# Forward pass of a 256-token network with several mixing branches

A Trainium2 kernel in Tile, and a series of changes to it. Each change is traced through the code, then its result is given.

Weights stream through `wp` in the fixed sequence of the list `order`, and each is split into a high and a low float32r part that `mm`, `mm1` or `gemm_nat` multiplies with a likewise split activation. The large products accumulate in the four banks of `psg`, while small products and transposes use four slots of tag `s` in `pss`. Attention, delta-rule, recurrent and pooling work is written as Python generators that `spawn` and `Lane` interleave with the weight stream, and counters such as `hq_ok` and `a_ok` hold a generator until another has issued its part. Tile orders an access after the conflicting accesses traced before it, and hands a slot of a tag to the next tile at that tile's first write. `VG` (`HV` and `HG`) takes over the slot of tag `P0a`, and `YH` that of `BH`.

## The inputs

The reference program's inputs, by name, type and shape:

~~~text
x: float32 [1, 256, 2048]
mem: float32 [1, 256, 2048]
norm_mix: float32 [1, 2048]
w_in: float32 [1, 2048, 12560]
dn_conv: float32 [1, 4, 3072]
dn_a_log: float32 [1, 8]
dn_dt_bias: float32 [1, 8]
dn_norm: float32 [1, 128]
swa_sinks: float32 [1, 8]
w_br_dn: float32 [1, 1024, 2048]
w_br_swa: float32 [1, 512, 2048]
w_br_sb: float32 [1, 512, 2048]
w_o: float32 [1, 2048, 2048]
norm_xattn: float32 [1, 2048]
norm_mem: float32 [1, 2048]
w_xq: float32 [1, 2048, 512]
w_xkv: float32 [1, 2048, 1024]
w_xo: float32 [1, 512, 2048]
norm_ffn: float32 [1, 2048]
w_up: float32 [1, 2048, 8192]
ffn_conv: float32 [1, 3, 8192]
w_down: float32 [1, 4096, 2048]
norm_final: float32 [2048]
w_in_2: float32 [1, 2048, 5120]
pool_w_2: float32 [1, 4, 256, 256]
pool_b_2: float32 [1, 4, 256]
pool_scale_2: float32 [1, 1024]
lb_logits_2: float32 [2, 1024]
hgrn_norm_w_2: float32 [1, 1024]
w_out_2: float32 [1, 2048, 2048]
norm_mix_pre_2: float32 [1, 2048]
norm_mix_post_2: float32 [1, 2048]
norm_mlp_pre_2: float32 [1, 2048]
norm_mlp_post_2: float32 [1, 2048]
w_mlp_in_2: float32 [1, 2048, 8192]
w_mlp_out_2: float32 [1, 8192, 2048]
~~~

## The kernel

This version passes the check below. Parts that the changes do not touch are left out, as marked.

~~~python
import math
from contextlib import ExitStack
import numpy as np
import concourse.bass as bass
from concourse import mybir
from concourse._compat import with_exitstack
F32 = mybir.dt.float32
F32R = mybir.dt.float32r
I32 = mybir.dt.int32
U32 = mybir.dt.uint32
AF = mybir.ActivationFunctionType
ALU = mybir.AluOpType
AX = mybir.AxisListType
T = 256
D = 2048
EPS = 1e-6
NEG = -1e30
DLEV = (2, 4, 8, 16, 32, 64)
HLEV = (1, 2, 4, 8, 16, 32, 64)
def _consts():
    p = np.arange(128)[:, None]
    f = np.arange(128)[None, :]
# ... lines 23 to 51 left out
_COFF, _CARR = _consts()
_VECS = [
# ... lines 54 to 59 left out
_VOFF = {}
# ... lines 61 to 64 left out
_VN = -(-_n // 16) * 16
FIRST = {"w_swa": 4, "w_o": 2, "w_mi": 4}
def _first(n):
    return [(t, k) for k in range(12) for t in range(n)] + [(t, k) for t in range(n) for k in range(12, 16)]
@with_exitstack
def tile_kernel(ctx, tc, a, out, dbg=None):
    nc = tc.nc
    V, S, G, PE = nc.vector, nc.scalar, nc.gpsimd, nc.tensor
    PSUM = bass.MemoryType.PSUM
    ctx.enter_context(tc.manual_schedule())
    cp = ctx.enter_context(tc.tile_pool(name="cp", bufs=1))
    wp = ctx.enter_context(tc.tile_pool(name="wp", bufs=3))
    tp = ctx.enter_context(tc.tile_pool(name="tp", bufs=2))
    psg = ctx.enter_context(tc.tile_pool(name="psg", bufs=4, space=PSUM))
    pss = ctx.enter_context(tc.tile_pool(name="pss", bufs=4, space=PSUM))
    cst = [cp.tile([128, _CARR[0].shape[1]], F32, name="cst0"), None, None]
    vec = cp.tile([128, _VN], F32, name="vec")
    def C(k):
        g, o, n = _COFF[k]
        return cst[g][:, o:o + n]
    def W(k):
        o, n = _VOFF[k]
        return vec[:, o:o + n]
    class Operand:
        def __init__(self, *octets):
            self.octets = octets
            self.ok = [False] * (8 * len(octets))
# ... lines 92 to 97 left out
    def octet(pool, name, tag=None):
        return pool.tile([128, 8, 2, T], F32R, name=name, tag=tag or name)
    P0 = (octet(cp, "P0a"), octet(cp, "P0b"))
    P1 = (octet(cp, "P1a"), octet(cp, "P1b"))
    def cs(c):
        return slice(128 * c, 128 * c + 128)
    LOGEXP = "natural_log_exp_and_others"
# ... lines 105 to 113 left out
    def act(o, i, f, **kw):
        table(f)
        return S.activation(o, i, f, **kw)
    def bc(ap, shape):
        return ap.to_broadcast(shape)
    def dump(name, ap):
        if dbg is not None and name in dbg:
            nc.sync.dma_start(dbg[name], ap)
    active = []
    def spawn(gen, wait=1):
        active.append([gen, wait])
    def slot(n=1):
        for _ in range(n):
# ... lines 127 to 134 left out
        def __init__(self):
            self.todo, self.busy = [], False
        def add(self, gen):
            self.todo.append(gen)
            if not self.busy:
                self.busy = True
                spawn(self.go())
        def go(self):
            while self.todo:
                yield from self.todo.pop(0)
            self.busy = False
    def until(done):
        n = 0
        while not done():
            slot()
            n += 1
            assert n < 5000
    def drain():
        until(lambda: not active)
    order = []
    def plan(name, first, n):
        order.extend((name, first + i) for i in range(n))
    plan("w_swa", 0, 12)
    plan("w_dn", 0, 64)
    plan("w_sbv", 0, 8)
    plan("w_sbqk", 0, 16)
    for d in range(4):
        plan("w_gate", 24 * d, 24)
        plan("w_br", 8 * d, 8)
    plan("w_o", 0, 32)
    plan("w_xq", 0, 8)
    plan("w_xk", 0, 8)
    plan("w_xv", 0, 8)
    plan("w_xo", 0, 8)
    plan("w_up", 0, 128)
    plan("w_down", 0, 64)
    plan("w_fq", 0, 16)
    plan("w_i", 0, 16)
    plan("w_fq", 16, 16)
    plan("w_g", 0, 16)
    plan("w_u", 0, 16)
    plan("w_out", 0, 2)
    plan("w_pool", 0, 2)
    plan("w_out", 2, 30)
    for q in range(4):
        plan("w_mi", 32 * q, 32)
        plan("w_mo", 32 * q, 32)
    NW = len(order)
    raws, splits = {}, {}
    st = {"load": 0, "split": 0, "next": 0}
    LOOK = 3
    def load():
# ... lines 187 to 189 left out
        r = wp.tile([128, 2, 8, 128], F32, name="wr", tag="wr", bufs=LOOK)
# ... lines 191 to 202 left out
    def split_hi():
# ... lines 204 to 208 left out
        h = wp.tile([128, 8, 128], F32R, name="wh", tag="wh", bufs=3)
        l = wp.tile([128, 8, 128], F32R, name="wl", tag="wl", bufs=3)
# ... lines 211 to 221 left out
    def split_now():
        w = split_hi()
        split_lo(w, 0)
        split_lo(w, 1)
    def mm(o, h, l, A, start, stop):
        both = A.rearrange("p a t -> p (a t)")
        if stop:
            PE.matmul(o[:, T:2 * T], l, A[:, 0], start=False, stop=False)
            PE.matmul(o, h, both, start=False, stop=True)
        else:
            PE.matmul(o, h, both, start=start, stop=False)
            PE.matmul(o[:, T:2 * T], l, A[:, 0], start=False, stop=False)
    def mm1(o, h, l, A, start, stop):
        PE.matmul(o, l, A[:, 0], start=start, stop=False)
        PE.matmul(o, h, A[:, 1], start=False, stop=False)
        PE.matmul(o, h, A[:, 0], start=False, stop=stop)
    banks = {"open": 0}
    def bank(name="pg"):
        until(lambda: banks["open"] < 4)
        banks["open"] += 1
        return psg.tile([128, 2 * T], F32, name=name, tag="g")
    def free(p):
        banks["open"] -= 1
    class Chunk:
# ... lines 246 to 261 left out
    def wait_for(A, k):
        until(lambda: A.ok[k])
    def gemm(A, nchunk=2, K0=0, o=None, first=True, last=True, ks=range(8), mm=mm):
        o = bank() if o is None else o
        o = o[:, 0:T] if mm is mm1 else o
        for c in range(nchunk):
            w = Chunk()
            for k in ks:
                kk = K0 + 8 * c + k
                wait_for(A, kk)
                mm(o, w.h[:, k], w.l[:, k], A[kk], first and c == 0 and k == ks[0],
                   last and c == nchunk - 1 and k == ks[-1])
                w.block()
        return o
    def gemm_first(A, n, then):
        ps = [bank() for _ in range(n)]
        for i, (t, k) in enumerate(_first(n)):
# ... lines 279 to 283 left out
            if k == 15:
                then(t, ps[t])
    def gemm_nat(A, cs_=range(8)):
        ps = []
        for c in cs_:
            w = Chunk()
            hv = w.h.rearrange("p (k n) c -> p k (n c)", k=2)
            lv = w.l.rearrange("p (k n) c -> p k (n c)", k=2)
            for t in range(2):
                if c == cs_[0]:
                    ps.append(bank("pn"))
                for k in range(2):
                    kk = 2 * c + k
                    wait_for(A, kk)
                    s, e = (c == cs_[0] and k == 0), (c == cs_[-1] and k == 1)
                    PE.matmul(ps[t], A[kk][:, 0, cs(t)], hv[:, k], start=s, stop=False)
                    PE.matmul(ps[t], A[kk][:, 1, cs(t)], hv[:, k], start=False, stop=False)
                    PE.matmul(ps[t], A[kk][:, 0, cs(t)], lv[:, k], start=False, stop=e)
                    w.block(2)
        return ps
# ... lines 304 to 322 left out
    def hi_lo(o):
        return (o[:, 0], o[:, 1]) if len(o.shape) == 3 else (o[:, :, 0], o[:, :, 1])
    def split(A, k, x, g=None):
        oh, ol = hi_lo(A[k])
        if g is None:
            S.activation(oh, x, AF.Copy)
        else:
            S.activation(oh, x, AF.Copy, scale=g)
        yield 2
        if g is None:
            V.tensor_sub(ol, x, oh.bitcast(F32))
        else:
            V.scalar_tensor_tensor(ol, x, g, oh.bitcast(F32), op0=ALU.mult, op1=ALU.subtract)
        for n in range(k.start, k.stop) if isinstance(k, slice) else (k,):
            A.ok[n] = True
    def run(g):
        for _ in g:
            pass
    def col_sums(o, x):
        for c in range(2):
            PE.matmul(o[:, c:c + 1], x[:, cs(c)], ones[:, 0:1], start=True, stop=True)
    class Norm:
        def __init__(self):
            self.R = tp.tile([128, T], F32, name="R", tag="R")
            self.rc = tp.tile([128, 2], F32, name="rc", tag="rc")
            self.ok = False
    def spread(r):
        dg = tp.tile([128, 2, 128], F32, name="dg", tag="dg", bufs=1)
        V.tensor_tensor(dg, bc(ident.unsqueeze(1), [128, 2, 128]),
                        bc(r.unsqueeze(2), [128, 2, 128]), op=ALU.mult)
        return dg
    def spread_mm(dg):
        ps = pss.tile([128, 512], F32, name="pr", tag="s")
        PE.matmul(ps[:, 0:T], ones, dg.rearrange("p a b -> p (a b)"), start=True, stop=True)
        return ps[:, 0:T]
    def rsqrt_tiles():
        return (tp.tile([128, 2], F32, name=n, tag=n) for n in ("nx", "nt"))
    def norm_gen(N, Sq, lag=10):
# ... lines 361 to 363 left out
        ps = pss.tile([128, 512], F32, name="pr", tag="s")
# ... lines 365 to 376 left out
    class Squares:
        def __init__(self, apart=False):
            self.S = tp.tile([128, 2, T], F32, name="Sq", tag="S")
            self.q, self.seen, self.done, self.last = self.S, 0, False, 13 if apart else 15
        def add(self, x, scale=1.0):
            i = self.seen
            self.seen += 1
            if i % 2 == 0 and i:
                self.q = tp.tile([128, 2, T], F32, name="q", tag="q")
            S.activation(self.q[:, i % 2], x, AF.Square, scale=scale)
            if i % 2 and i <= self.last:
                q = self.q
                yield 3
                yield from self.take(q, i == self.last)
# ... lines 391 to 399 left out
    wpool = swa_scope.enter_context(tc.tile_pool(name="swa", bufs=1, side="right"))
    SWkv = wpool.tile([128, 2, T], F32, name="SWkv")
    SWq = wpool.tile([128, 4, T], F32, name="SWq")
    startup = ExitStack()
    xp = startup.enter_context(tc.tile_pool(name="xp", bufs=1, side="right"))
    xg = xp.tile([128, 16 + 2 * T], F32, name="xg")
    xs = [xg[:, 16:].rearrange("p (k t) -> p k t", k=2)]
    xs += [xp.tile([128, 2, T], F32, name=f"x{j}") for j in range(1, 8)]
    abr = xp.tile([128, 256], F32, name="abr")
    def load_x(j):
        nc.sync.dma_start(xs[j], a["x"][:, 2 * j:2 * j + 2])
# ... lines 411 to 422 left out
    abw = xp.tile([128, 16, 32], F32R, name="abw")
# ... lines 424 to 427 left out
    pab = pss.tile([128, 512], F32, name="pab", tag="s")
    def take_x(j):
        gens = [split(Ax, k, xs[j][:, k % 2], xg[:, k:k + 1]) for k in (2 * j, 2 * j + 1)]
        for n in range(3):
            for g in gens:
                next(g, None)
# ... lines 434 to 441 left out
    def ab_mm(kk):
        PE.matmul(pab[0:32], abw[:, kk], Ax[kk].rearrange("p a t -> p (a t)"), start=(kk == 0),
                  stop=(kk == 15))
    def sw_gen(dst, p):
        yield from evac(dst, p, Nx, G)
        sw_ok[0] += 1
# ... lines 448 to 473 left out
    ap_ = ac.enter_context(tc.tile_pool(name="ap", bufs=1))
    def col16(name):
        return ap_.tile([128, 8, 2], F32, name=name)
    cst[1] = ap_.tile([128, _CARR[1].shape[1]], F32, name="cst1")
    nc.scalar.dma_start(cst[1], a["cst1"])
    abT = ap_.tile([32, T], F32, name="abT")
    beta, ngc, eg, neg, kd = (col16(n) for n in ("beta", "ngc", "eg", "neg", "kd"))
    gcT = ap_.tile([16, 128], F32, name="gcT")
    xab, eab, uab, gab = (col16(n) for n in ("xa", "xe", "xu", "xg"))
    ea = ap_.tile([128, 8], F32, name="ea")
    def ab_gen():
# ... lines 485 to 491 left out
        ps = pss.tile([128, 512], F32, name="pt", tag="s")
        for c in range(2):
            PE.transpose(ps[:, 32 * c:32 * c + 32], abT[:, cs(c)], ident[0:32, 0:32])
        abt = tp.tile([128, 2, 128], F32, name="dg", tag="dg", bufs=1)[:, :, 0:32]
# ... lines 496 to 520 left out
        ps = pss.tile([128, 512], F32, name="pt", tag="s")
# ... lines 522 to 530 left out
        ps = pss.tile([128, 512], F32, name="pt", tag="s")
# ... lines 532 to 535 left out
        yield 2
    lane0, lane1 = Lane(), Lane()
    lane0.add(ab_gen())
    startup.close()
    vS = wpool.tile([128, 2, 128], F32, name="vS")
    slope = [2.0 ** -(h + 1) for h in range(8)]
    Ay = Operand(*P1)
    def swa_v():
        while sw_ok[0] < 2:
            yield 1
        yield 8
        ps = pss.tile([128, 512], F32, name="pt", tag="s")
        for c in range(2):
            PE.transpose(ps[:, cs(c)], SWkv[:, 1, cs(c)], ident)
        S.copy(vS.rearrange("p a b -> p (a b)"), ps[:, 0:T])
        yield 4
    def swa_gen(j):
        while sw_ok[0] < 3 + j:
            yield 1
        sink = W("swa_sinks")
        hs = (j, j + 4)
        sc = wpool.tile([128, 2, 384], F32, name="sc", tag="sc")
        halves = [slice(64 * x, 64 * x + 64) for x in range(2)]
        yield 6
        pcs = [pss.tile([128, 512], F32, name="psc", tag="s") for _ in range(2)]
        for x, o in enumerate(halves):
            PE.matmul(pcs[x][:, 0:128], SWq[o, j, 0:128], SWkv[o, 0, 0:128], start=True, stop=True)
        for x, o in enumerate(halves):
            PE.matmul(pcs[x][:, 128:384], SWq[o, j, 128:256], SWkv[o, 0, :], start=True, stop=True)
        for x in range(2):
# ... lines 566 to 568 left out
        mx, nm, es, sm = (wpool.tile([128, 2, 2], F32, name=n, tag=n) for n in ("mx", "nm", "es", "sm"))
# ... lines 570 to 582 left out
        for x in range(2):
            act(sc[:, x, 0:128], sc[:, x, 0:128], AF.Exp, bias=nm[:, x, 0:1], scale=0.125,
                accum_out=sm[:, x, 0:1])
            act(sc[:, x, 128:384], sc[:, x, 128:384], AF.Exp, bias=nm[:, x, 1:2], scale=0.125,
                accum_out=sm[:, x, 1:2])
            yield 3
# ... lines 589 to 591 left out
        for x in range(2):
            V.tensor_scalar(sc[:, x, 0:128], sc[:, x, 0:128], sm[:, x, 0:1], None, op0=ALU.mult)
            V.tensor_scalar(sc[:, x, 128:384], sc[:, x, 128:384], sm[:, x, 1:2], None, op0=ALU.mult)
        yield 14
        pT = wpool.tile([128, 2, 384], F32, name="pT", tag="pT")
        for x in range(2):
            ps = pss.tile([128, 512], F32, name="pt", tag="s")
            for b in range(3):
                PE.transpose(ps[:, cs(b)], sc[:, x, cs(b)], ident)
            S.copy(pT[:, x], ps[:, 0:384])
            yield 3
        yield 3
        ps = pss.tile([128, 512], F32, name="po", tag="s")
        for x, o in enumerate(halves):
            PE.matmul(ps[o, 0:128], vS[:, 0, o], pT[:, x, 0:128], start=True, stop=True)
        for x, o in enumerate(halves):
            PE.matmul(ps[o, 128:256], vS[:, 0, o], pT[:, x, 128:256], start=True, stop=False)
        for x, o in enumerate(halves):
            PE.matmul(ps[o, 128:256], vS[:, 1, o], pT[:, x, 256:384], start=False, stop=True)
        yield 1
        yield from split(Ay, 8 + j, ps[:, 0:T])
    lane1.add(swa_v())
    for j in range(4):
        lane1.add(swa_gen(j))
    for t in range(FIRST["w_swa"], 6):
        spawn(sw_gen(SWq[:, t - 2], gemm(Ax)))
    dpool = ac.enter_context(tc.tile_pool(name="dn", bufs=1))
    rawp = []
    for i in range(2):
        r = dpool.tile([128, T + 3], F32, name=f"craw{i}")
        G.memset(r[:, 0:3], 0.0)
        rawp.append(r)
    cvw = W("dn_conv").rearrange("p (t w) -> p t w", w=4)
    dkw = 128.0 ** -0.5
    X1 = dpool.tile([128, 4, 128], F32, name="X1")
    G.memset(X1, 0.0)
    onesr = dpool.tile([16, 128], F32R, name="onesr")
    V.tensor_copy(onesr, ones[0:16])
    def grp(name, tag=None):
        return dpool.tile([128, 4, 128], F32, name=name, tag=tag or name)
    def flip(src):
        ps = pss.tile([128, 4, 128], F32, name="pz", tag="s")
        for u in range(4):
            PE.transpose(ps[:, u], src(u), ident)
        return ps
    def unit(QK, base, u):
        return QK[:, base + u // 2, cs(u % 2)]
    class Delta:
        def __init__(self, g):
            self.g, self.ok, self.gc, self.conv = g, [False, False], None, 0
            self.r = dpool.tile([128, 8], F32, name=f"lr{g}")
        def start(self):
            self.QK = dpool.tile([128, 6, T], F32, name="QK", tag="QK", bufs=2)
            self.z = dpool.tile([128, 2, T], F32, name="z", tag="z", bufs=3)
        def prepare(self):
# ... lines 647 to 650 left out
            kn = self.kn = dpool.tile([128, 4, 128], F32, name="kn", tag="kn", bufs=2)
            junk = dpool.tile([128, 128], F32, name="junk", tag="junk")
            x, t = (dpool.tile([128, 8], F32, name=n) for n in (f"lx{g}", f"lt{g}"))
# ... lines 654 to 670 left out
    def decays(g):
        gr = dpool.tile([16, 4, 128], F32, name="gr", tag="LT")
        gh, gl = (dpool.tile([16, 512], F32R, name=n, tag=m) for n, m in (("gh", "qkT"), ("gl", "Z")))
# ... lines 674 to 679 left out
    def delta_gen(d, then):
        while not d.ok[1]:
            yield 1
        g, QK, kn, r = d.g, d.QK, d.kn, d.r
        us = slice(4 * g, 4 * g + 4)
        def cols(t):
            return t.rearrange("p z c -> p (z c)")[:, us]
        vn, knT = grp("vn"), grp("knT")
        S.copy(knT, flip(lambda u: kn[:, u]))
        gh, gl = d.gc
        yield 5
        dT, dm = grp("dT"), grp("dm")
        psd = pss.tile([128, 4, 128], F32, name="pd", tag="s")
        pd2 = psd.rearrange("p a b -> p (a b)")
# ... lines 694 to 696 left out
        V.tensor_scalar(dT, dT, 0.0, None, op0=ALU.min)
        S.copy(vn, flip(lambda u: unit(QK, 4, u)))
        yield 2
        pqk = pss.tile([128, 4, 128], F32, name="pqk", tag="s")
        for u in range(4):
            PE.matmul(pqk[:, u], knT[:, u], unit(QK, 2, u), start=True, stop=True)
        yield 2
        act(dT, dT, AF.Exp)
        qkT = grp("qkT")
        S.copy(qkT, pqk)
        rq, rqe = (dpool.tile([128, 4], F32, name=n) for n in (f"rq{g}", f"rqe{g}"))
        V.tensor_scalar(rq, r[:, 4:8], dkw, None, op0=ALU.mult)
        V.tensor_mul(rqe, rq, cols(eg))
        G.tensor_tensor(dm, dT, bc(C("triu").unsqueeze(1), [128, 4, 128]), op=ALU.mult)
        LT = grp("LT")
        Xc, Zc = (dpool.tile([128, 4, 32], F32, name=n, tag=n) for n in ("Xc", "Zc"))
        quads = [slice(b, b + 32) for b in range(0, 128, 32)]
        pkk = pss.tile([128, 4, 128], F32, name="pkk", tag="s")
        for u in range(4):
            PE.matmul(pkk[:, u], knT[:, u], knT[:, u], start=True, stop=True)
        for u in range(4):
            V.scalar_tensor_tensor(LT[:, u], pkk[:, u], cols(beta)[:, u:u + 1], dT[:, u],
                                   op0=ALU.mult, op1=ALU.mult)
        for b in quads:
            V.tensor_tensor(Zc[b], LT[b, :, b], bc(C("m1t")[b].unsqueeze(1), [32, 4, 32]), op=ALU.mult)
        V.tensor_tensor(Zc, Zc, bc(C("i32").unsqueeze(1), [128, 4, 32]), op=ALU.add)
        V.transpose(Xc.rearrange("p a b -> p (a b)"), Zc.rearrange("p a b -> p (a b)"))
        yield 10
        for h in DLEV[:4]:
            def left(b, u):
                return Xc[b, u].rearrange("p (n two h) -> p n two h", two=2, h=h)[:, :, 0, :]
            Y = dpool.tile([128, 4, 16], F32, name="Y", tag="Y")
            py = pss.tile([128, 4, 16], F32, name="py", tag="s")
            for u in range(4):
                for b in quads:
                    PE.matmul(py[b, u], LT[b, u, b], left(b, u), start=True, stop=True)
            V.tensor_tensor(Y, py, bc(C(f"dl{h}").unsqueeze(1), [128, 4, 16]), op=ALU.mult)
            if h > 2:
                V.transpose(Zc.rearrange("p a b -> p (a b)"), Xc.rearrange("p a b -> p (a b)"))
            else:
                V.tensor_tensor(qkT, qkT, dm, op=ALU.mult)
                yield 3
            yield 6
            py = pss.tile([128, 4, 16], F32, name="py", tag="s")
            for u in range(4):
                for b in quads:
# ... lines 743 to 747 left out
        py = pss.tile([128, 4, 32], F32, name="py", tag="s")
        pairs = ((quads[0], quads[1]), (quads[2], quads[3]))
        for u in range(4):
            for lo, hi in pairs:
                PE.matmul(py[hi, u], LT[lo, u, hi], Xc[lo, u], start=True, stop=True)
        Y = dpool.tile([128, 4, 32], F32, name="Y2", tag="Y2")
        for lo, hi in pairs:
# ... lines 755 to 758 left out
        py = pss.tile([128, 4, 32], F32, name="py", tag="s")
# ... lines 760 to 765 left out
        Z = grp("Z")
        lo, hi = slice(0, 64), slice(64, 128)
        py = pss.tile([128, 4, 64], F32, name="py", tag="s")
        for u in range(4):
            PE.matmul(py[hi, u], LT[lo, u, hi], X1[lo, u, lo], start=True, stop=True)
        Y = dpool.tile([128, 4, 64], F32, name="Y3", tag="Y3")
# ... lines 772 to 774 left out
        py = pss.tile([128, 4, 64], F32, name="py", tag="s")
# ... lines 776 to 778 left out
        yield 6
        S.copy(Z, flip(lambda u: X1[:, u]))
        kdc, St, vp, oi = (dpool.tile([128, 2, 128], F32, name=n, tag=n) for n in ("kdc", "St", "vp", "oi"))
        vnew, o = grp("vnew", tag="dm"), grp("o", tag="dT")
        for hh in range(2):
            V.tensor_scalar(kdc[:, hh], kn[:, 2 * hh], cols(kd)[:, 2 * hh:2 * hh + 1], None, op0=ALU.mult)
        yield 4
        def solve(c, rhs):
            ps = pss.tile([128, 2, 128], F32, name="pu", tag="s")
# ... lines 788 to 794 left out
        ps = pss.tile([128, 2, 128], F32, name="pS", tag="s")
        for hh in range(2):
            PE.matmul(ps[:, hh], kdc[:, hh], vnew[:, 2 * hh], start=True, stop=True)
        S.copy(St, ps)
        yield 4
        ps = pss.tile([128, 2, 128], F32, name="pS", tag="s")
        for hh in range(2):
            PE.matmul(ps[:, hh], knT[:, 2 * hh + 1], St[:, hh], start=True, stop=True)
# ... lines 803 to 806 left out
        po = pss.tile([128, 2, 128], F32, name="po", tag="s")
        for hh in range(2):
            PE.matmul(po[:, hh], qkT[:, 2 * hh], vnew[:, 2 * hh], start=True, stop=True)
        for hh in range(2):
            S.activation(o[:, 2 * hh], po[:, hh], AF.Copy, scale=rq[:, 2 * hh:2 * hh + 1])
        yield 3
        solve(1, [vp[:, 0], vp[:, 1]])
        po = pss.tile([128, 2, 128], F32, name="po", tag="s")
        for hh in range(2):
            PE.matmul(po[:, hh], unit(QK, 2, 2 * hh + 1), St[:, hh], start=True, stop=True)
        for hh in range(2):
            S.activation(oi[:, hh], po[:, hh], AF.Copy, scale=rqe[:, 2 * hh + 1:2 * hh + 2])
        yield 4
        po = pss.tile([128, 2, 128], F32, name="po", tag="s")
        for hh in range(2):
            PE.matmul(po[:, hh], qkT[:, 2 * hh + 1], vnew[:, 2 * hh + 1], start=True, stop=True)
        for hh in range(2):
            u = 2 * hh + 1
# ... lines 825 to 827 left out
        ss, x, t = (dpool.tile([128, 4], F32, name=f"{n}{g}") for n in ("ss", "sx", "st"))
# ... lines 829 to 840 left out
        y = dpool.tile([128, 2, T], F32, name="y", tag="y")
# ... lines 842 to 858 left out
    def z_gen(d, i, p):
        yield from evac(d.z[:, i], p, Nx, G)
        d.conv += 1
# ... lines 862 to 888 left out
    spool = ac.enter_context(tc.tile_pool(name="sb", bufs=1, side="right"))
    SBk = spool.tile([128, 4, T], F32, name="SBk")
    SBv = spool.tile([128, 4, T], F32, name="SBv")
    SBq = spool.tile([128, 4, T], F32, name="SBq")
    sb_ok = [0]
    def sb_gen(hd):
        while sb_ok[0] <= hd:
            yield 1
        q, k = SBq[:, hd], SBk[:, hd]
        zm = spool.tile([128, 384], F32, name="zm", tag="zm", bufs=2)
        lt = spool.tile([128, 384], F32, name="lt", tag="lt", bufs=2)
        ps = pss.tile([128, 512], F32, name="pz", tag="s")
# ... lines 901 to 905 left out
        S.activation(lt, zm, AF.Abs)
        act(lt, lt, AF.Exp, scale=-1.0)
        act(lt, lt, AF.Ln, bias=1.0)
        yield 7
        V.scalar_tensor_tensor(lt, zm, 0.0, lt, op0=ALU.max, op1=ALU.add)
        yield 10
        ps = pss.tile([128, 512], F32, name="pz", tag="s")
        PE.matmul(ps[:, 0:128], C("tril"), lt[:, 0:128], start=True, stop=True)
        PE.matmul(ps[:, 128:256], C("tril"), lt[:, 128:256], start=True, stop=False)
# ... lines 915 to 921 left out
        ps = pss.tile([128, 512], F32, name="pz", tag="s")
# ... lines 923 to 927 left out
    def sbv_gen(pn):
        for t in range(2):
            S.activation(SBv[:, :, cs(t)], pn[t].rearrange("p (n c) -> p n c", n=4), AF.Copy,
                         scale=Nx.rc[:, t:t + 1])
            free(pn[t])
            yield 2
    def sbk_gen(hd, p):
        yield from evac(SBk[:, hd], p, Nx, G)
        sb_ok[0] += 1
# ... lines 937 to 943 left out
    def ch(g):
        return slice(512 * g, 512 * g + 512)
    def gate_gen(o, ps):
        for t in range(2):
            act(o[t], ps[t], AF.Sigmoid, scale=Nx.rc[:, t:t + 1])
            free(ps[t])
            yield 2
    def gate(o):
        spawn(gate_gen(o, gemm_nat(Ax)))
        return o
    g0 = gate([tp.tile([128, 512], F32, name="g3", tag="g3") for _ in range(2)])
# ... lines 955 to 957 left out
    xc = ctx.enter_context(tc.tile_pool(name="xc", bufs=1))
    X = xc.tile([128, 16, T], F32, name="X")
    MT = mc.enter_context(tc.tile_pool(name="mt", bufs=1)).tile([128, 16, T], F32, name="MT")
    mc2 = ExitStack()
    mp = mc2.enter_context(tc.tile_pool(name="mm", bufs=1))
    M = mp.tile([128, 2, D], F32, name="M")
# ... lines 964 to 974 left out
    def merged_gen():
        for j in range(8):
            while merged[0] < 3 * (j // 2 + 1):
                yield 1
            ps = pss.tile([128, 2, T], F32, name="px", tag="s")
# ... lines 980 to 997 left out
    for d in range(4):
        g = []
        for b in range(3):
# ... lines 1001 to 1003 left out
            if d == 0 or d == 1 and b == 0:
                g.append(gate([mp.tile([128, 512], F32, name=f"g{b}{t}") for t in range(2)]))
# ... lines 1006 to 1034 left out
    def mem_gen():
        for kk in range(16):
            yield from split(Amem, kk, MT[:, kk], W("norm_mem")[:, kk:kk + 1])
# ... lines 1038 to 1042 left out
    xpool = xa.enter_context(tc.tile_pool(name="xa", bufs=1, side="right"))
    QT = xpool.tile([128, 4, T], F32, name="QT")
    KT = xpool.tile([128, 4, T], F32, name="KT")
    Vn = xpool.tile([128, 2, 512], F32, name="Vn")
    pTs = [xpool.tile([128, 2, T], F32, name=f"xpT{hd}") for hd in range(4)]
    k_ok, x_ok = [0], [0]
    def kt_gen(i, p):
        yield from evac(KT[:, i], p, Nm)
        k_ok[0] += 1
    xsc = 128.0 ** -0.5
    def xattn_gen(hd):
        while k_ok[0] <= hd:
            yield 1
        ps = pss.tile([128, 2, T], F32, name="px", tag="s")
        for c in range(2):
            PE.matmul(ps[:, c], QT[:, hd, cs(c)], KT[:, hd], start=True, stop=True)
        mx, sm = (xpool.tile([128, 2], F32, name=n, tag=n, bufs=2) for n in ("xmx", "xsm"))
        pr = xpool.tile([128, 2, T], F32, name="xpr", tag="xpr", bufs=2)
# ... lines 1061 to 1071 left out
        ps = pss.tile([128, 2, T], F32, name="px", tag="s")
# ... lines 1073 to 1089 left out
    def pv_gen(hd):
        ps = pss.tile([128, 512], F32, name="px", tag="s")
# ... lines 1092 to 1116 left out
    fp = fc.enter_context(tc.tile_pool(name="ff", bufs=1))
    Aff = Operand(*P0, octet(fp, "P2a"), octet(fp, "P2b"))
    rawf = []
    for i in range(2):
        r = fp.tile([128, 2, T + 2], F32, name=f"fraw{i}")
# ... lines 1122 to 1140 left out
    for c in range(32):
        cv = fp.tile([128, 2, T], F32, name="cv", tag="cv", bufs=3)
# ... lines 1143 to 1146 left out
    gfp = fp.tile([128, 16], F32, name="gfp")
# ... lines 1148 to 1152 left out
    def norm2_gen():
# ... lines 1154 to 1156 left out
        ps = pss.tile([128, 512], F32, name="pr", tag="s")
# ... lines 1158 to 1161 left out
        y = tp.tile([128, 2], F32, name="ny", tag="ny")
# ... lines 1163 to 1189 left out
    hp = hc.enter_context(tc.tile_pool(name="hg", bufs=1))
    BH = hp.tile([128, 16, T], F32, name="BH", tag="BH")
    BL, HQ = BH[:, 0:8], BH[:, 8:16]
    HK = hp.tile([128, 8, T], F32, name="HK", tag="HK")
    VG = cp.tile([128, 2, 8, T], F32, name="VG", tag="P0a")
    HV, HG = VG[:, 0], VG[:, 1]
    cst[2] = hp.tile([128, _CARR[2].shape[1]], F32, name="cst2")
    nc.scalar.dma_start(cst[2], a["cst2"])
    lb, ilb, nilb = (hp.tile([128, 8], F32, name=n) for n in ("lb", "ilb", "nilb"))
    lt_ = hp.tile([128, 2, 8], F32, name="lt_")
# ... lines 1200 to 1209 left out
        V.tensor_scalar(nilb, lb, -1.0, None, op0=ALU.add)
        V.tensor_scalar(ilb, nilb, -1.0, None, op0=ALU.mult)
        yield 1
    bl_ok, hq_ok, a_ok, g_ok = [0], [0], [0], [0]
    def pre_gen():
        while bl_ok[0] < 8:
            yield 1
        for n in range(4):
            act(BL[:, 2 * n:2 * n + 2], BL[:, 2 * n:2 * n + 2], AF.Sigmoid)
            yield 2
        for hd in range(8):
            V.tensor_scalar(HK[:, hd], BL[:, hd], nilb[:, hd:hd + 1], ilb[:, hd:hd + 1],
                            op0=ALU.mult, op1=ALU.add)
            V.tensor_scalar(BL[:, hd], BL[:, hd], ilb[:, hd:hd + 1], lb[:, hd:hd + 1],
                            op0=ALU.mult, op1=ALU.add)
            yield 2
        for n in range(4):
            act(BL[:, 2 * n:2 * n + 2], BL[:, 2 * n:2 * n + 2], AF.Ln)
            yield 3
        for hd in range(8):
            V.tensor_tensor_scan(BL[:, hd], C("rst"), BL[:, hd], 0.0, op0=ALU.mult, op1=ALU.add)
            yield 3
    def hgrn_gen(g):
        while hq_ok[0] < 2 * g + 2:
            yield 1
        hs = slice(2 * g, 2 * g + 2)
        bl, q, k = BL[:, hs], HQ[:, hs], HK[:, hs]
        AT = hp.tile([128, 4, 128], F32, name="AT", tag="AT", bufs=2)
        A2 = hp.tile([128, 2, 128], F32, name="A2", tag="A2", bufs=2)
        pq = hp.tile([128, 2, T], F32, name="pq", tag="Wt", bufs=4)
        dc = hp.tile([128, 4], F32, name="dc", tag="dc", bufs=2)
        def halves(t, h):
            v = t.rearrange("p a t -> p (a t)").rearrange("p (n two h) -> p n two h", two=2, h=h)
            return v[:, :, 0, :], v[:, :, 1, :]
        def exponents(h):
            Wt = hp.tile([128, 2, T], F32, name="Wt", tag="Wt", bufs=4)
# ... lines 1246 to 1248 left out
                def tot(c):
                    return bc(c4[:, :, c, 63:64].unsqueeze(2), [128, 2, 1, 64])
# ... lines 1251 to 1266 left out
        def factors(Wt, h):
            wL, wR = halves(Wt, h)
            G.tensor_tensor(wL, wL, halves(k, h)[0], op=ALU.mult)
            G.tensor_tensor(wR, wR, halves(q, h)[1], op=ALU.mult)
        def level(W_, h):
            if h == 128:
                ps = pss.tile([128, 2, 128], F32, name="ph", tag="s")
# ... lines 1274 to 1276 left out
            elif h > 16:
                ps = pss.tile([128, 4, 64], F32, name="ph", tag="s")
# ... lines 1279 to 1285 left out
            else:
                ps = pss.tile([128, 4, 64], F32, name="ph", tag="s")
# ... lines 1288 to 1298 left out
        W_ = exponents(levels[0])
        yield 2
        act(W_, W_, AF.Exp)
        yield 3
        factors(W_, levels[0])
        ps = pss.tile([128, 512], F32, name="ph", tag="s")
        for i in range(4):
            PE.matmul(ps[:, i:i + 1], pq[:, i // 2, cs(i % 2)], ones[:, 0:1], start=True, stop=True)
        V.tensor_copy(dc, ps[:, 0:4])
# ... lines 1308 to 1310 left out
        for n, h in enumerate(levels):
# ... lines 1312 to 1321 left out
            if nxt:
                factors(Wn, nxt)
                W_ = Wn
            yield 3
        yield 2
        ps = pss.tile([128, 2, 2, 128], F32, name="ph", tag="s")
        for a_ in range(2):
            v0, v1 = HV[:, 2 * g, cs(a_)], HV[:, 2 * g + 1, cs(a_)]
            PE.matmul(ps[:, 0, a_], AT[:, 2 * a_], v0, start=True, stop=True)
            PE.matmul(ps[:, 1, a_], A2[:, a_], v0, start=True, stop=False)
            PE.matmul(ps[:, 1, a_], AT[:, 2 * a_ + 1], v1, start=False, stop=True)
        yield 2
        S.copy(HV[:, 2 * g:2 * g + 2], ps.rearrange("p b a d -> p b (a d)"))
        a_ok[0] += 1
    YH = []
    def hout_gen(g):
        while g_ok[0] < 2 + 2 * (g // 2) or a_ok[0] < 4:
            yield 1
        if not YH:
            YH.append(Operand(octet(hp, "YH", "BH"), P0[1]))
        if g == 1:
            yield 16
        v2 = slice(2 * g, 2 * g + 2)
        o = hp.tile([128, 2, 256], F32, name="ho", tag="ho", bufs=2)
        V.tensor_tensor(o, HV[:, v2], HG[:, v2], op=ALU.mult)
        j = hp.tile([128, 128], F32, name="hj", tag="hj", bufs=2)
        ss, x, t = (hp.tile([128, 4], F32, name=n, tag=n, bufs=2) for n in ("hs", "hx", "ht"))
        yield 3
        for b in range(2):
            for a_ in range(2):
                S.activation(j, o[:, b, cs(a_)], AF.Square, accum_out=ss[:, 2 * b + a_:2 * b + a_ + 1])
        yield 5
        V.tensor_scalar(x, ss, 1.0 / 128, EPS, op0=ALU.mult, op1=ALU.add)
        yield 3
        yield from rsqrt(ss, x, t, 6)
        o4 = o.rearrange("p b (a d) -> p (b a) d", a=2)
        V.tensor_tensor(o4, o4, bc(ss.unsqueeze(2), [128, 4, 128]), op=ALU.mult)
        yield 14
        ps = pss.tile([128, 2, 2, 128], F32, name="ph", tag="s")
        for a_ in range(2):
            for b in range(2):
                PE.transpose(ps[:, a_, b], o[:, b, cs(a_)], ident)
        yield 1
        for a_ in range(2):
            kk = 2 * g + a_
            yield from split(YH[0], kk, ps[:, a_].rearrange("p b d -> p (b d)"),
                             W("hgrn_norm_w_2")[:, kk:kk + 1])
    def bl_gen(i, p, dst, count):
        yield from evac(dst[:, i], p, Np)
        count[0] += 1
    def nat_gen(hf, pn, fn):
        for t in range(2):
            while not Np.ok:
                yield 1
            fn(slice(4 * hf + t, 4 * hf + t + 3, 2), t, pn[t].rearrange("p (n c) -> p n c", n=2))
            free(pn[t])
            yield 2
    spawn(lb_gen(), 8)
    for i in range(8):
        spawn(bl_gen(i, gemm(Ah3), BL, bl_ok))
    lane1.add(pre_gen())
    for hf in range(2):
        spawn(nat_gen(hf, gemm_nat(Ah3), lambda d, t, p: S.activation(
            HV[:, d], p, AF.Copy, scale=Np.rc[:, t:t + 1])))
    for i in range(8):
        spawn(bl_gen(i, gemm(Ah3), HQ, hq_ok))
        if i == 1:
            lane1.add(hgrn_gen(0))
        if i == 3:
            lane0.add(hgrn_gen(1))
    lane1.add(hgrn_gen(2))
    lane0.add(hgrn_gen(3))
    def hg_fn(d, t, p):
        act(HG[:, d], p, AF.Sigmoid, scale=Np.rc[:, t:t + 1])
        g_ok[0] += 1
    for hf in range(2):
        spawn(nat_gen(hf, gemm_nat(Ah3), hg_fn))
    for g in range(4):
        (lane1, lane0)[g % 2].add(hout_gen(g))
    until(lambda: a_ok[0] == 4)
    s2 = hp.tile([128, 8 * T], F32, name="s2", tag="HK")[:, 0:4 * (T + 16)]
    sA, sB = (s2.rearrange("p (n a t) -> p n a t", n=2, a=2)[:, n] for n in range(2))
    for t in (sA, sB):
        G.memset(t[:, :, 0:16], 0.0)
    Ad = Operand(P0[1], P0[1])
    u_ok, u_free = [0], [0]
    pbs = hp.tile([128, 8], F32, name="pbs")
    V.tensor_mul(pbs, W("pool_b_2"), W("pool_scale_2"))
    def u_gen(U, j, p):
        u = U[:, j, 16:]
        S.copy(u, p[:, T:2 * T])
        yield 2
        V.tensor_add(u, u, p[:, 0:T])
        free(p)
        V.tensor_tensor(u, u, Np.R, op=ALU.mult)
        yield 2
        u_ok[0] += 1
    def window_gen(n, g, U):
        while u_ok[0] < 2 * n + 2:
            yield 1
        src, w = U, 1
        for i in range(g + 1):
            dst = sB if src is sA else sA
            (G if g else V).tensor_tensor(dst[:, :, 16:], src[:, :, 16:], src[:, :, 16 - w:16 - w + T],
                                          op=ALU.add)
            src, w = dst, 2 * w
            yield 5 if g else 1
        cn = C("cnt")[:, 16 * g:16 * g + 16].unsqueeze(1)
        V.tensor_tensor(src[:, :, 16:32], src[:, :, 16:32], bc(cn, [128, 2, 16]), op=ALU.mult)
        dt = hp.tile([128, 2, T], F32, name="dt", tag="Wt", bufs=4)
        V.scalar_tensor_tensor(dt, src[:, :, 16:], 1.0 / w, U[:, :, 16:], op0=ALU.mult, op1=ALU.subtract)
        u_free[0] += 1
        yield 2
        yield from split(Ad, slice(2 * g, 2 * g + 2), dt)
    def pool_gen(g, p):
        yp = hp.tile([128, 2, T], F32, name="yp", tag="yp", bufs=2)
        for j in range(2):
            kk = 2 * g + j
            S.activation(yp[:, j], p[:, j], AF.Identity, scale=W("pool_scale_2")[:, kk:kk + 1],
                         bias=pbs[:, kk:kk + 1])
        yield 3
        k = slice(8 + 2 * g, 10 + 2 * g)
        oh, ol = hi_lo(YH[0][k])
        V.tensor_copy(oh, yp)
        V.tensor_sub(ol, yp, oh.bitcast(F32))
        for n in range(k.start, k.stop):
            YH[0].ok[n] = True
    for n, g in enumerate((3, 2, 1, 0)):
        U = hp.tile([128, 2, T + 16], F32, name="U", tag="U", bufs=2)
        G.memset(U[:, :, 0:16], 0.0)
        for j in range(2):
            spawn(u_gen(U, j, gemm(Ah3)))
        spawn(window_gen(n, g, U))
        until(lambda: u_free[0] >= n)
    until(lambda: YH and all(YH[0].ok[0:8]))
    three = [gemm(YH[0], 1, 0, bank(), True, False) for _ in range(2)]
    for c in range(2):
        w = Chunk()
        for gi in range(2):
            g = 3 - 2 * c - gi
            ps = pss.tile([128, 2, T], F32, name="pp", tag="s")
            for j in range(2):
                for k in range(2):
                    b = 4 * gi + 2 * j + k
                    wait_for(Ad, 2 * g + k)
                    mm1(ps[:, j], w.h[:, b], w.l[:, b], Ad[2 * g + k], k == 0, k == 1)
                    w.block()
            spawn(pool_gen(g, ps))
    three.append(gemm(YH[0], 1, 0, bank(), True, False))
    for p in three:
        gemm(YH[0], 1, 8, p, False, True, range(7, -1, -1))
    dump("yo", YH[0].octets[0].bitcast(F32))
    M2 = cp.tile([128, 16, T], F32, name="M2", tag="P0a")
    class Post:
        def __init__(self):
            self.Sq = Squares(True)
            self.early = False
            self.ps = None
        def sums(self):
# ... lines 1481 to 1484 left out
            self.ps = pss.tile([128, 512], F32, name="pr", tag="s")[:, 0:T]
# ... lines 1486 to 1491 left out
        def norm(self):
            until(lambda: self.early and self.Sq.seen == 16)
            PE.matmul(self.ps, ones, self.Sq.q[:, 1], start=False, stop=True)
            R = tp.tile([128, 3, T], F32, name="g3", tag="g3")
# ... lines 1496 to 1507 left out
    def mix_gen(n, p):
# ... lines 1509 to 1514 left out
        t = hp.tile([128, T], F32, name="t", tag="t", bufs=3)
# ... lines 1516 to 1550 left out
    ec = ctx.enter_context(tc.tile_pool(name="ec", bufs=1))
# ... lines 1552 to 1555 left out
    ss7 = ec.tile([128, 2, 4], F32, name="ss7")
    pre7 = ec.tile([128, 2], F32, name="pre7")
    def flip_x_gen():
        while not all(A2_.ok):
            yield 1
        XT = nat["XT"] = cp.tile([128, 2, D], F32, name="XT", tag="P0a")
        for g in range(4):
            for c in range(2):
                ps = pss.tile([128, 4, 128], F32, name="px", tag="s")
# ... lines 1565 to 1571 left out
        nat["MN"] = xc.tile([128, 2, D], F32, name="MN", tag="X")
    def gain_gen():
        z = ec.tile([128, 4096], F32, name="z7", tag="P2a")
        nat["G7"], nat["j7"], nat["dg"] = z[:, 0:D], z[:, D:D + 512], z[:, D + 512:D + 768]
        yield 60
        nc.sync.dma_start(nat["G7"], a["g7"])
    def relu_gen(A, n, p):
        t = ec.tile([128, T], F32, name="t", tag="t", bufs=8)
# ... lines 1580 to 1603 left out
    for q in range(4):
        A = Operand(*octs[q % 2])
# ... lines 1606 to 1619 left out
    for b in by_pe:
        sums[b] = pss.tile([128, 512], F32, name="pf", tag="s")
        PE.matmul(sums[b], ident, XT[:, b[0], ch(b[1])], start=True, stop=False)
    x7, y7, t7 = (ec.tile([128, 2], F32, name=n) for n in ("x7", "y7", "t7"))
    dg7 = nat["dg"].rearrange("p (c t) -> p c t", c=2)
    def last(c):
        m = MN[:, c, ch(3)]
        V.tensor_add(m, m, ps[c])
        S.activation(j7, m, AF.Square, accum_out=ss7[:, c, 3:4])
    def mean(c):
        V.tensor_scalar(x7[:, c:c + 1], ss7[:, c, 3:4], 1.0 / D, pre7[:, c:c + 1], op0=ALU.mult, op1=ALU.add)
        act(y7[:, c:c + 1], x7[:, c:c + 1], AF.Ln)
        act(y7[:, c:c + 1], y7[:, c:c + 1], AF.Exp, scale=-0.5)
# ... lines 1633 to 1638 left out
    def gain(c):
        m = MN[:, c, ch(3)]
        V.tensor_tensor(m, m, G7[:, ch(3)], op=ALU.mult)
    def store(c, g):
        nc.sync.dma_start(out[:, c, ch(g)], XT[:, c, ch(g)])
    def total(c, g):
        o = XT[:, c, ch(g)]
        V.scalar_tensor_tensor(o, MN[:, c, ch(g)], y7[:, c:c + 1], o, op0=ALU.mult, op1=ALU.add)
        store(c, g)
    def total_pe(c, g):
        PE.matmul(sums[c, g], dg7[:, c], MN[:, c, ch(g)], start=False, stop=True)
        S.copy(XT[:, c, ch(g)], sums[c, g])
        store(c, g)
# ... lines 1652 to 1671 left out
def _tiles(w):
    k, n = w.shape
    w = w.reshape(k // 1024, 8, 128, n // 128, 128).transpose(3, 0, 2, 1, 4)
    return w.reshape(-1, 128, 1024)
def _rows(w):
    return w.reshape(-1, 2, 128, 512).transpose(0, 2, 1, 3).reshape(-1, 128, 1024)
def _feat(x):
    return x.T.reshape(-1, 128, x.shape[0]).transpose(1, 0, 2)
def _vec(v):
    return v.reshape(-1, 128).T
# ... lines 1682 to 1749 left out
def kernel(**inputs):
# ... lines 1751 to 1756 left out
    for k, v in arrays.items():
        aps[k[3:-5]] = nc.dram_tensor(k, v.shape, mybir.dt.from_np(v.dtype), kind="ExternalInput").ap()
    out = nc.dram_tensor("out_0_dram", (128, 2, D), F32, kind="ExternalOutput").ap()
# ... lines 1760 to 1765 left out
~~~

## The check

Each version is built for the chip and then run in the instruction-level simulator with its race detector on. The run must end, and the outputs must be finite and agree with the reference within bounds. A version can fail by a data race (a PSUM bank conflict among them), a semaphore race, a deadlock, NaN or inf, wrong values, a read of memory that it has not written, or a refusal by the build. The simulator fills memory that was never written with NaN and refuses most reads of bytes that still belong to an earlier tile. Tile gives a tile its slot at its first write; tiles of one tag take their slots in the order in which the code first writes them, while other ready work may be reordered; a deadlock over slots is found when the kernel is built.

## Change 1, to the kernel above

~~~diff
--- before.py
+++ after.py
@@ -602,11 +602,10 @@
             yield 3
         yield 3
         ps = pss.tile([128, 512], F32, name="po", tag="s")
-        for x, o in enumerate(halves):
+        for x in range(2):
+            o = slice(64 * x, 64 * x + 64)
             PE.matmul(ps[o, 0:128], vS[:, 0, o], pT[:, x, 0:128], start=True, stop=True)
-        for x, o in enumerate(halves):
             PE.matmul(ps[o, 128:256], vS[:, 0, o], pT[:, x, 128:256], start=True, stop=False)
-        for x, o in enumerate(halves):
             PE.matmul(ps[o, 128:256], vS[:, 1, o], pT[:, x, 256:384], start=False, stop=True)
         yield 1
         yield from split(Ay, 8 + j, ps[:, 0:T])
~~~

The change merges the three loops of output matmuls in `swa_gen` into one, so that each half issues its three matmuls in succession. Two things are to be checked: whether no `start=True` matmul on the same bank and quadrants falls between the two matmuls that accumulate into `ps[o, 128:256]`, and whether the recomputed `o` selects the same partitions and columns as `halves[x]`.

`ps` is `[128, 512]` F32, 2 KiB per partition, so both halves lie in one bank: `x` = 0 on partitions 0 to 63 (quadrants 0 and 1), `x` = 1 on 64 to 127 (quadrants 2 and 3). Per half the order is now `ps[o, 0:128]` with `start=True`, `ps[o, 128:256]` with `start=True`, then `start=False` directly after. The Trainium skill, "PSUM — Partial Sum Buffer", states that such a start clears written-bits, not data, over the bank in the quadrants written. The second start leaves the finished product in columns 0 to 127 intact. The starts for `x` = 1 touch other quadrants, and no `yield` lets another generator in, so the third matmul adds to the second.

`slice(64 * x, 64 * x + 64)` has the bounds of `halves[x]` for `x` = 0 and 1. It selects the same partitions of `ps` and the same 64 columns of `vS`, and `o` is not read afterwards.

The same six matmuls stand before the same `yield 1`, so slot requests keep their order, and `split` reads `ps[:, 0:T]` after all six.

Verdict: it passes the check.

Result: the version passed the check.

## Change 2, to the kernel above

~~~diff
--- before.py
+++ after.py
@@ -543,7 +543,6 @@
     def swa_v():
         while sw_ok[0] < 2:
             yield 1
-        yield 8
         ps = pss.tile([128, 512], F32, name="pt", tag="s")
         for c in range(2):
             PE.transpose(ps[:, cs(c)], SWkv[:, 1, cs(c)], ident)
@@ -1210,7 +1209,9 @@
         V.tensor_scalar(nilb, lb, -1.0, None, op0=ALU.add)
         V.tensor_scalar(ilb, nilb, -1.0, None, op0=ALU.mult)
         yield 1
-    bl_ok, hq_ok, a_ok, g_ok = [0], [0], [0], [0]
+    bl_ok, hq_ok, v_ok, a_ok, g_ok = [0], [0], [0], [0], [0]
+    a_done = [False] * 4
+    lane2, lane3 = Lane(), Lane()
     def pre_gen():
         while bl_ok[0] < 8:
             yield 1
@@ -1301,6 +1302,7 @@
         act(W_, W_, AF.Exp)
         yield 3
         factors(W_, levels[0])
+        yield 6
         ps = pss.tile([128, 512], F32, name="ph", tag="s")
         for i in range(4):
             PE.matmul(ps[:, i:i + 1], pq[:, i // 2, cs(i % 2)], ones[:, 0:1], start=True, stop=True)
@@ -1322,8 +1324,9 @@
             if nxt:
                 factors(Wn, nxt)
                 W_ = Wn
-            yield 3
-        yield 2
+            yield 6
+        while v_ok[0] < 2 + 2 * (g // 2):
+            yield 1
         ps = pss.tile([128, 2, 2, 128], F32, name="ph", tag="s")
         for a_ in range(2):
             v0, v1 = HV[:, 2 * g, cs(a_)], HV[:, 2 * g + 1, cs(a_)]
@@ -1333,13 +1336,12 @@
         yield 2
         S.copy(HV[:, 2 * g:2 * g + 2], ps.rearrange("p b a d -> p b (a d)"))
         a_ok[0] += 1
+        a_done[g] = True
     YH = []
     def hout_gen(g):
-        while g_ok[0] < 2 + 2 * (g // 2) or a_ok[0] < 4:
-            yield 1
-        if not YH:
-            YH.append(Operand(octet(hp, "YH", "BH"), P0[1]))
-        if g == 1:
+        while g_ok[0] < 2 + 2 * (g // 2) or not a_done[g]:
+            yield 1
+        if g % 2:
             yield 16
         v2 = slice(2 * g, 2 * g + 2)
         o = hp.tile([128, 2, 256], F32, name="ho", tag="ho", bufs=2)
@@ -1357,6 +1359,10 @@
         o4 = o.rearrange("p b (a d) -> p (b a) d", a=2)
         V.tensor_tensor(o4, o4, bc(ss.unsqueeze(2), [128, 4, 128]), op=ALU.mult)
         yield 14
+        while a_ok[0] < 4:
+            yield 1
+        if not YH:
+            YH.append(Operand(octet(hp, "YH", "BH"), P0[1]))
         ps = pss.tile([128, 2, 2, 128], F32, name="ph", tag="s")
         for a_ in range(2):
             for b in range(2):
@@ -1380,24 +1386,31 @@
     for i in range(8):
         spawn(bl_gen(i, gemm(Ah3), BL, bl_ok))
     lane1.add(pre_gen())
-    for hf in range(2):
-        spawn(nat_gen(hf, gemm_nat(Ah3), lambda d, t, p: S.activation(
-            HV[:, d], p, AF.Copy, scale=Np.rc[:, t:t + 1])))
+    def hv_fn(d, t, p):
+        S.activation(HV[:, d], p, AF.Copy, scale=Np.rc[:, t:t + 1])
+        v_ok[0] += 1
+    def q_gen(i, p):
+        V.tensor_tensor(HQ[:, i], p, Np.R, op=ALU.mult)
+        free(p)
+        yield 2
+        hq_ok[0] += 1
+    spawn(nat_gen(0, gemm_nat(Ah3), hv_fn))
     for i in range(8):
-        spawn(bl_gen(i, gemm(Ah3), HQ, hq_ok))
+        spawn(q_gen(i, gemm(Ah3, mm=mm1)))
         if i == 1:
             lane1.add(hgrn_gen(0))
         if i == 3:
             lane0.add(hgrn_gen(1))
     lane1.add(hgrn_gen(2))
     lane0.add(hgrn_gen(3))
+    for g in range(4):
+        (lane2, lane3)[g % 2].add(hout_gen(g))
     def hg_fn(d, t, p):
         act(HG[:, d], p, AF.Sigmoid, scale=Np.rc[:, t:t + 1])
         g_ok[0] += 1
-    for hf in range(2):
-        spawn(nat_gen(hf, gemm_nat(Ah3), hg_fn))
-    for g in range(4):
-        (lane1, lane0)[g % 2].add(hout_gen(g))
+    spawn(nat_gen(0, gemm_nat(Ah3), hg_fn))
+    spawn(nat_gen(1, gemm_nat(Ah3), hv_fn))
+    spawn(nat_gen(1, gemm_nat(Ah3), hg_fn))
     until(lambda: a_ok[0] == 4)
     s2 = hp.tile([128, 8 * T], F32, name="s2", tag="HK")[:, 0:4 * (T + 16)]
     sA, sB = (s2.rearrange("p (n a t) -> p n a t", n=2, a=2)[:, n] for n in range(2))
@@ -1409,11 +1422,8 @@
     V.tensor_mul(pbs, W("pool_b_2"), W("pool_scale_2"))
     def u_gen(U, j, p):
         u = U[:, j, 16:]
-        S.copy(u, p[:, T:2 * T])
-        yield 2
-        V.tensor_add(u, u, p[:, 0:T])
+        V.tensor_tensor(u, p, Np.R, op=ALU.mult)
         free(p)
-        V.tensor_tensor(u, u, Np.R, op=ALU.mult)
         yield 2
         u_ok[0] += 1
     def window_gen(n, g, U):
@@ -1450,7 +1460,7 @@
         U = hp.tile([128, 2, T + 16], F32, name="U", tag="U", bufs=2)
         G.memset(U[:, :, 0:16], 0.0)
         for j in range(2):
-            spawn(u_gen(U, j, gemm(Ah3)))
+            spawn(u_gen(U, j, gemm(Ah3, mm=mm1)))
         spawn(window_gen(n, g, U))
         until(lambda: u_free[0] >= n)
     until(lambda: YH and all(YH[0].ok[0:8]))
~~~

The change splits the `HV` and `HG` passes into halves, adds `v_ok` and two lanes for `hout_gen`, moves `HQ` and `U` to `mm1`, and alters several waits. Two things are to be checked: whether the `v_ok` threshold in `hgrn_gen` covers both heads of `HV` that it reads and is always reached, and whether `YH` takes the `BH` slot only after the last use of `BL` and `HQ`.

`hv_fn` runs for `t` = 0 and 1 in each half, so `v_ok` is 2 once indices 0 to 3 of `HV` are written and 4 once 4 to 7 are. Groups 0 and 1 wait for 2, groups 2 and 3 for 4, which covers indices `2 * g` and `2 * g + 1`. Both halves are spawned before `until(lambda: a_ok[0] == 4)`, and `hout_gen` waits on lanes of its own, so the count is reached.

`YH` is appended behind `while a_ok[0] < 4`, after every group's last use of `BL` and `HQ`. That place holds.

`Chunk()` takes no name; its weights come in the sequence of `order`. There `plan("w_i", 0, 16)`, `plan("w_fq", 16, 16)` and `plan("w_g", 0, 16)` stand unchanged. The code now consumes 8 chunks for `HV`, 16 for `HQ`, 8 for `HG`, 8 for `HV` and 8 for `HG`. `HQ` indices 0 to 3 get `w_i` 8 to 15, and 4 to 7 get `w_fq` 16 to 23. The first `HG` half gets `w_fq` 24 to 31, the second `HV` half `w_g` 0 to 7. Both totals are 48 and all chunks have one shape, so the build accepts it and these products use the wrong weights.

Verdict: it gives wrong values.

Result: the version gave wrong values.

~~~text
output 0 (1, 256, 2048): relative error 7.827e-01 (under 2e-2 is asked for); farthest at (0, 112, 89): -1.2475038766860962 for 5.624630451202393
~~~

## Change 3, to the kernel above

~~~diff
--- before.py
+++ after.py
@@ -708,7 +708,7 @@
         V.tensor_scalar(rq, r[:, 4:8], dkw, None, op0=ALU.mult)
         V.tensor_mul(rqe, rq, cols(eg))
         G.tensor_tensor(dm, dT, bc(C("triu").unsqueeze(1), [128, 4, 128]), op=ALU.mult)
-        LT = grp("LT")
+        LT, qkT = grp("LT"), grp("qkT")
         Xc, Zc = (dpool.tile([128, 4, 32], F32, name=n, tag=n) for n in ("Xc", "Zc"))
         quads = [slice(b, b + 32) for b in range(0, 128, 32)]
         pkk = pss.tile([128, 4, 128], F32, name="pkk", tag="s")
~~~

The change adds a second `grp("qkT")` call beside that for `LT`, rebinding `qkT` after the copy from `pqk`. Two things are to be checked: whether the `qkT` that the multiply by `dm` reads holds the values copied from `pqk`, and whether the single slot of tag `qkT` passes between its successive tiles with no read of a tile that does not own it and no circular wait.

`S.copy(qkT, pqk)` writes the tile from the first `qkT = grp("qkT")`. A few lines later `LT, qkT = grp("LT"), grp("qkT")` binds the name to a new tile object; `grp` only calls `dpool.tile`, and no line copies the old contents over. In the first pass of `for h in DLEV[:4]`, `h` is 2, so the `else` branch runs `V.tensor_tensor(qkT, qkT, dm, op=ALU.mult)`. Its output and its first input are both the new tile, and no earlier line writes that tile.

`dpool` has `bufs=1`, so tag `qkT` has one slot. The printed code touches the first tile only in the copy, so its slot can be released after that and no circular wait arises. The new tile takes the slot at its first write, which is the multiply itself. That instruction's read of the new `qkT` meets bytes that still belong to the earlier `qkT`, and the simulator refuses it.

Both tiles have the one slot of the tag, so its bytes may still hold the copied values; the program nevertheless reads a tile that no line has written.

Verdict: it reads memory that it has not written, or goes out of bounds.

Result: the version read memory that it had not written, or went out of bounds.

~~~text
RuntimeError: Attempt to read data for sbuf tensor qkT_1324 (id: 180) accessed memory that's potentially conflicting with
  - qkT_1316 (line 631, id: 176)
~~~
